# A change to a kernel

A Trainium2 kernel in Tile. Each change is traced through the code before it is run; then its result is given, and at the end why.

## The inputs

From the reference program:

~~~python
D_MODEL = 1024
BATCH = 1
SEQ = 512
DEPTH = 1
CHUNK = 64
Q_BLOCK = 128
N_MEM = 256
EPS = 1e-6
SSD_HEADS = 16
SSD_HEAD_DIM = 64
SSD_D_INNER = SSD_HEADS * SSD_HEAD_DIM
SSD_GROUPS = 4
SSD_STATE = 128
SSD_CONV = 4
SSD_XBC = SSD_D_INNER + 2 * SSD_GROUPS * SSD_STATE
MLA_HEADS = 16
MLA_Q_RANK = 384
MLA_KV_RANK = 256
MLA_NOPE = 64
MLA_ROPE = 32
MLA_V = 64
ROPE_THETA = 10000.0
MIX_WIDTH = SSD_D_INNER + MLA_HEADS * MLA_V
IN_SSD = SSD_D_INNER + SSD_XBC + SSD_HEADS
IN_MLA = MLA_Q_RANK + MLA_KV_RANK + MLA_ROPE
IN_WIDTH = IN_SSD + IN_MLA
MEM_HEADS = 4
MEM_HEAD_DIM = D_MODEL // MEM_HEADS
D_FF = 2816
FFN_CONV = 3
kernel_name = "hybrid_ssd_mla_memory_convffn_block"
~~~

The reference program's inputs, by name, type and shape:

~~~text
x: float32 [1, 512, 1024]
mem: float32 [1, 256, 1024]
positions: int32 [1, 512]
norm_mix_w: float32 [1, 1024]
w_in: float32 [1, 1024, 3760]
ssd_conv_w: float32 [1, 4, 2048]
ssd_conv_b: float32 [1, 2048]
ssd_dt_bias: float32 [1, 16]
ssd_a_log: float32 [1, 16]
ssd_d: float32 [1, 16]
ssd_norm_w: float32 [1, 1024]
mla_q_norm_w: float32 [1, 384]
mla_w_q_up: float32 [1, 384, 1536]
mla_kv_norm_w: float32 [1, 256]
mla_w_kv_up: float32 [1, 256, 2048]
w_out: float32 [1, 2048, 1024]
norm_memx_w: float32 [1, 1024]
norm_mem_w: float32 [1, 1024]
w_mem_q: float32 [1, 1024, 1024]
w_mem_k: float32 [1, 1024, 1024]
w_mem_v: float32 [1, 1024, 1024]
w_mem_o: float32 [1, 1024, 1024]
norm_ffn_w: float32 [1, 1024]
w_ffn_up: float32 [1, 1024, 5632]
ffn_conv_w: float32 [1, 3, 5632]
ffn_conv_b: float32 [1, 5632]
w_ffn_down: float32 [1, 2816, 1024]
norm_final_w: float32 [1024]
~~~

## The kernel

This version passes the check below. Parts that the changes do not touch are left out, as marked.

~~~python
import numpy as np
import concourse.bass as bass
import concourse.tile as tile
from concourse import mybir
from concourse._compat import with_exitstack
F32 = mybir.dt.float32
F32R = mybir.dt.float32r
I32 = mybir.dt.int32
AF = mybir.ActivationFunctionType
ALU = mybir.AluOpType
AX = mybir.AxisListType
P = 128
T = 512
NT = T // P
D = 1024
KD = D // P
EPS = 1e-6
SSD_H, SSD_G, SSD_N = 16, 4, 128
HPG = SSD_H // SSD_G
GW = 256
MLA_H, QR, KVR, NOPE, ROPE, VD = 16, 384, 256, 64, 32, 64
QH = NOPE + ROPE
KROWS = QH + NT
C_X, C_B, C_C, C_DT = 1024, 2048, 2560, 3072
LATW = SSD_H + QR + KVR + ROPE
MEM_H, MEM_D, NMEM = 4, 256, 256
FF = 2816
FM = FF // P
MASK_NEG = -float(2 ** 100)
PLAN = ('z z z z d a l l b', 'l l d a i n b p1 t0 p1 t1 t2', 'p1 d a t3 p1 t4 b p1', 'p1 d U p2 b p3 s S')
def shape_constants():
    t = np.arange(P)[:, None]
    l = np.arange(P)[None, :]
    cen = ((t > 63) & (t <= l)).astype(np.float32) - ((t > l) & (t <= 63))
    c = np.concatenate([t == l, t <= l, cen, t <= l, t > l, np.ones((P, P))], axis=1).astype(np.float32)
    m = np.zeros((NT, 2, 2, T), np.float32)
    for j in range(NT):
        m[j, 0, 0, j * P:j * P + 64] = 1.0
        m[j, 1, 0, j * P + 64:(j + 1) * P] = MASK_NEG
    f = np.array([np.float32(1.0) / np.float32(np.float64(10000.0) ** np.float64(np.float32(i) / np.float32(ROPE)))
                  for i in range(0, ROPE, 2)], np.float32).reshape(1, ROPE // 2)
    return c, m, f
def two_pi_parts():
    rest, parts = 2.0 * np.pi, []
    for _ in range(3):
        e = int(np.floor(np.log2(rest))) - 11
        p = np.floor(rest / 2.0 ** e) * 2.0 ** e
        parts.append(float(p))
        rest -= p
    return parts
@with_exitstack
def tile_block(ctx, tc, x, mem, positions, norm_mix_w, w_in, ssd_conv_w, ssd_conv_b, ssd_dt_bias,
               ssd_a_log, ssd_d, ssd_norm_w, mla_q_norm_w, mla_w_q_up, mla_kv_norm_w, mla_w_kv_up,
               w_out, norm_memx_w, norm_mem_w, w_mem_q, w_mem_k, w_mem_v, w_mem_o, norm_ffn_w,
               w_ffn_up, ffn_conv_w, ffn_conv_b, w_ffn_down, norm_final_w, consts, masks, inv_freq,
               out):
    nc = tc.nc
    PS = bass.MemoryType.PSUM
    base = ctx.enter_context(tc.tile_pool(name="base", bufs=1))
    psum = ctx.enter_context(tc.tile_pool(name="psum", bufs=1, space=PS))
    dram = ctx.enter_context(tc.tile_pool(name="dram", bufs=1, space=bass.MemoryType.DRAM))
    def bank(tag, bufs):
        return psum.tile([P, 512], F32, name=tag, tag=tag, bufs=bufs)
    def acc_bank():
        return bank("acc", 3)
    def tr_bank():
        return bank("tr", 2)
    def s_bank():
        return bank("s", 2)
    def pv_bank():
        return bank("pv", 1)
    def f32(ap):
        return ap.bitcast(F32)
    def split(hi, lo, src, scale=None):
        if scale is None:
            first = nc.scalar.copy(hi, src)
            nc.vector.tensor_tensor(lo, src, f32(hi), ALU.subtract)
            return first.ins
        else:
            nc.scalar.activation(hi, src, AF.Copy, scale=scale)
            nc.vector.scalar_tensor_tensor(lo, src, scale, f32(hi), ALU.mult, ALU.subtract)
    def mm3(acc, lhs, rhs, first, last):
        (lh, ll), (rh, rl) = lhs, rhs
        nc.tensor.matmul(acc, lhsT=lh, rhs=rh, start=first, stop=False)
        nc.tensor.matmul(acc, lhsT=lh, rhs=rl, start=False, stop=False)
        nc.tensor.matmul(acc, lhsT=ll, rhs=rh, start=False, stop=last)
    def tsl(t):
        return slice(t * P, (t + 1) * P)
    cst = base.tile([P, 2 * P], F32, name="cst")
    ident, tril = cst[:, 0:P], cst[:, P:2 * P]
    act_tiles = [base.tile([P, KD, T], F32R, name=f"A{i}", tag=f"A{i}", bufs=1) for i in "hl"]
    neg_half = base.tile([P, 1], F32, name="neg_half")
    nc.vector.memset(neg_half, -0.5)
    def transpose(dst, src):
        n = src.shape[0]
        nc.tensor.transpose(dst, src, ident[:n, :n])
    def row_tile(r, src):
        n = r.shape[-1]
        nc.sync.dma_start(r, src.broadcast_to([P, n]))
        return r
    def k4(shape, name, dt=F32):
        return base.tile(list(shape), dt, name=name, tag="k4", bufs=13)
    def k1(shape, name, dt=F32):
        return base.tile(list(shape), dt, name=name, tag="k1", bufs=8)
    def kx(shape, name, dt=F32):
        return base.tile(list(shape), dt, name=name, tag="kx", bufs=1)
    def small(shape, name, bufs=4, dt=F32):
        return base.tile(shape, dt, name=name, tag=name, bufs=bufs)
    def rstd_of(ss, n, tag=""):
        ms = small([P, 1], "ms" + tag, 2 if tag else 4)
        nc.vector.tensor_scalar(ms, ss, 1.0 / n, EPS, ALU.mult, ALU.add)
        rs = small([P, 1], "rs" + tag, 2 if tag else 4)
        nc.gpsimd.tensor_tensor(rs, ms, neg_half, ALU.pow)
        return rs
    pool_helps = [False]
    def wload(src, a, b):
        raw = base.tile([P, a, b], F32, name="wr", tag="wr", bufs=3)
        nc.sync.dma_start(raw, src)
        return raw
    def wsplit(raw, pool=False):
        _, a, b = raw.shape
        hi = base.tile([P, a, b], F32R, name="wh", tag="wh", bufs=4)
        lo = base.tile([P, a, b], F32R, name="wl", tag="wl", bufs=4)
        if pool or (pool_helps[0] and a > 1):
            nc.scalar.copy(hi, raw)
            nc.vector.tensor_tensor(lo[:, 0:a // 2], raw[:, 0:a // 2], f32(hi[:, 0:a // 2]), ALU.subtract)
            nc.gpsimd.tensor_tensor(lo[:, a // 2:], raw[:, a // 2:], f32(hi[:, a // 2:]), ALU.subtract)
        else:
            split(hi, lo, raw)
        return hi, lo
    def wpage(src, a, b):
        return wsplit(wload(src, a, b))
    def wcols(w, c0, n, k0=0):
        v = w[k0:k0 + D, c0:c0 + n].rearrange("(k p) c -> p k c", p=P)
        if n == P:
            hi, lo = wpage(v, KD, n)
            return [(hi[:, 4 * j:4 * j + 4], lo[:, 4 * j:4 * j + 4]) for j in range(2)]
        kn = 1024 // n
        return [wpage(v[:, kn * j:kn * j + kn], kn, n) for j in range(KD // kn)]
    def fm_pass(acc, pages, m, act, n0, n1):
        for k in range(KD):
            hi, lo = pages[k // 4]
            mm3(acc[:, n0:n1], (hi[:, k % 4, tsl(m)], lo[:, k % 4, tsl(m)]),
                (act[0][:, k, n0:n1], act[1][:, k, n0:n1]), k == 0, k == KD - 1)
    def gemm_fm(pages, m, act, n, evac):
        acc = acc_bank()[:, :n]
        fm_pass(acc, pages, m, act, 0, n)
        evac(acc)
    def gemm_tm(pages, t, act, n, evac, new=acc_bank, between=None):
        ah, al = act
        acc = new()[:, :n]
        for k in range(KD):
            if between and k == KD // 2:
                between()
            kn = KD // len(pages)
            hi, lo = pages[k // kn]
            mm3(acc, (ah[:, k, tsl(t)], al[:, k, tsl(t)]), (hi[:, k % kn], lo[:, k % kn]), k == 0, k == KD - 1)
        evac(acc)
    def sq_part(src, ss, junk):
        nc.scalar.activation(junk, src, AF.Square, accum_out=ss)
    def ss_total(parts):
        ss = small([P, 1], "ss")
        nc.vector.tensor_reduce(ss, parts, axis=AX.X, op=ALU.add)
        return ss
    def norm_T(xn, src, wrow, hi, lo, t, ss=None, bank=tr_bank):
        if ss is None:
            ss = small([P, 1], "ss")
            nc.scalar.activation(xn, src, AF.Square, accum_out=ss)
        rs = rstd_of(ss, D)
        for j in range(2):
            h = slice(512 * j, 512 * (j + 1))
            nc.vector.scalar_tensor_tensor(xn[:, h], src[:, h], rs, wrow[:, h], ALU.mult, ALU.mult)
            ps = bank().rearrange("p (k t) -> p k t", k=4)
            for k in range(4):
                transpose(ps[:, k], xn[:, tsl(4 * j + k)])
            split(hi[:, 4 * j:4 * j + 4, tsl(t)], lo[:, 4 * j:4 * j + 4, tsl(t)], ps)
    def act_pair(tag, shape=(P, KD, T)):
        return [base.tile(list(shape), F32R, name=f"{tag}{i}", tag=f"{tag}{i}", bufs=1) for i in "hl"]
    def page(name):
        return base.tile([P, 2, T], F32R, name=name, tag="L", bufs=5)
    hT = act_tiles
    fcw = base.tile([P, 3, 2 * FM], F32, name="fcw")
    fcb = base.tile([P, 2 * FM], F32, name="fcb")
    scw = base.tile([P, 4, 16], F32, name="scw")
    cosb = base.tile([P, NT, ROPE], F32, name="cosb")
    sinb = base.tile([P, NT, ROPE], F32, name="sinb")
    dt = base.tile([P, NT, SSD_H], F32, name="dt")
    dec = base.tile([P, 3, NT, SSD_H], F32, name="dec")
    cenT = base.tile([P, NT, SSD_H], F32, name="cenT")
    acT = dram.tile([NT, SSD_H, P], F32, name="acT")
    memT_d = dram.tile([P, 2, KD, NMEM], F32, name="memT_d")
    x1_d = dram.tile([NT, P, D], F32, name="x1_d")
# ... lines 193 to 195 left out
    def lat_units(c0, n):
        box = {}
        def unit(t, between=None):
            gemm_tm(box["p"], t, hT, n, lambda a: nc.scalar.copy(lat[:, t, c0:c0 + n], a), between=between)
        return [lambda t=t, **kw: unit(t, **kw) for t in range(NT)], box
    lat0, lat0_box = lat_units(0, 256)
    nw = k4([1, D], "nw")
    nc.sync.dma_start(nw, norm_mix_w)
    xt = [k4([P, D], "x") for t in range(NT)]
    for h in range(2):
        nc.sync.dma_start(xt[0][:, 512 * h:512 * (h + 1)], x[0, tsl(0), 512 * h:512 * (h + 1)])
    nc.sync.dma_start(ident, consts[:, 0:P])
    raws = [wload(w_in[0][512 * j:512 * (j + 1), C_DT:C_DT + 256].rearrange("(k p) c -> p k c", p=P), 4, 256)
            for j in range(2)]
    for t in range(1, NT):
        nc.sync.dma_start(xt[t], x[0, tsl(t), :])
    nc.sync.dma_start(tril, consts[:, P:2 * P])
    ones = k1([1, P], "ones")
    nc.vector.memset(ones, 1.0)
    scb = base.tile([P, 16], F32, name="scb")
    drow = base.tile([P, SSD_H], F32, name="drow")
    wrow = []
    E_ = mybir.EngineType
    with tc.manual_schedule(engines={E_.PE, E_.Activation, E_.DVE}):
        for h in range(2):
            wrow.append(s_bank())
            nc.tensor.matmul(wrow[h], lhsT=ones, rhs=nw[:, 512 * h:512 * (h + 1)], start=True, stop=True)
        xns = [k4([P, D], "xn") for _ in range(NT)]
        ss0 = k1([P, 2], "ss0")
        for h in range(2):
# ... lines 226 to 229 left out
        def sq(t):
            ss = small([P, 1], "ss")
            nc.scalar.activation(xns[t], xt[t], AF.Square, accum_out=ss)
            rstd[t] = rstd_of(ss, D)
        def tr(t):
            for j in range(2):
                h = slice(512 * j, 512 * (j + 1))
                nc.vector.scalar_tensor_tensor(xns[t][:, h], xt[t][:, h], rstd[t], wrow[j], ALU.mult, ALU.mult)
                ps = ps_[t, j] = (pv_bank() if (2 * t + j) % 3 == 2 else tr_bank()).rearrange("p (k t) -> p k t", k=4)
                for k in range(4):
                    transpose(ps[:, k], xns[t][:, tsl(4 * j + k)])
        def ev(t):
            for j in range(2):
                last = split(hT[0][:, 4 * j:4 * j + 4, tsl(t)], hT[1][:, 4 * j:4 * j + 4, tsl(t)], ps_[t, j])
            return last
# ... lines 245 to 252 left out
        def turn_next(t):
            tr(t)
            if t + 1 < NT and t > 1:
                sq(t + 1)
            return ev(t)
# ... lines 258 to 261 left out
        last = turned[0]
    dcst = k4([P, 4 * P], "dcst")
    nc.sync.dma_start(dcst, consts[:, 2 * P:])
    nc.sync.dma_start(drow, ssd_d.broadcast_to([P, SSD_H]))
    W = NT * SSD_H
    dtw = k4([P, 16, 64], "dtw")
    bias = row_tile(dtw[:, 0, 0:SSD_H], ssd_dt_bias)
    alog = row_tile(dtw[:, 0, 16:16 + SSD_H], ssd_a_log)
    ea = dtw[:, 0, 32:32 + SSD_H]
    nc.scalar.activation(ea, alog, AF.Exp)
    nc.vector.tensor_scalar(ea, ea, -1.0, None, ALU.mult)
    dt_n = iter(range(1, 16))
    def dt_tile(name):
        return dtw[:, next(dt_n)].rearrange("p (t h) -> p t h", t=NT)
    u = dt_tile("u")
    nc.vector.tensor_tensor(u, lat[:, :, 0:SSD_H], bias.unsqueeze(1).broadcast_to([P, NT, SSD_H]), ALU.add)
    e = dt_tile("e")
    nc.vector.scalar_tensor_tensor(e, u, -1.0, u, ALU.mult, ALU.min)
    nc.scalar.activation(e, e, AF.Exp)
    den = dt_tile("den")
    nc.vector.tensor_scalar(den, e, 2.0, None, ALU.add)
    nc.vector.reciprocal(den, den)
    sv = dt_tile("sv")
# ... lines 285 to 287 left out
    ser = dt_tile("ser")
    nc.vector.tensor_scalar(ser, s2, 1.0 / 19, None, ALU.mult)
    for i in range(17, 2, -2):
        nc.vector.scalar_tensor_tensor(ser, ser, 1.0 / i, s2, ALU.add, ALU.mult)
# ... lines 292 to 294 left out
    adt = dt_tile("adt")
    nc.vector.tensor_tensor(adt, dt, ea.unsqueeze(1).broadcast_to([P, NT, SSD_H]), ALU.mult)
    adt2 = adt.rearrange("p t h -> p (t h)")
    cen = dcst[:, 0:P]
    ps = s_bank()
    nc.tensor.matmul(ps[0:W, 0:P], lhsT=adt2, rhs=cen, start=True, stop=True)
    act_ = k1([W, P], "acT_sb")
    nc.vector.tensor_copy(act_, ps[0:W, 0:P])
    nc.sync.dma_start(acT.rearrange("t h l -> (t h) l"), act_)
    ps = s_bank()
    nc.tensor.matmul(ps[:, 0:W], lhsT=cen, rhs=adt2, start=True, stop=True)
    nc.vector.tensor_copy(cenT.rearrange("p t h -> p (t h)"), ps[:, 0:W])
    ps = s_bank()
    for i in range(3):
        nc.tensor.matmul(ps[:, i * W:(i + 1) * W], lhsT=dcst[:, tsl(i + 1)], rhs=adt2, start=True, stop=True)
    nc.scalar.activation(dec.rearrange("p i t h -> p (i t h)"), ps[:, 0:3 * W], AF.Exp)
    cw = k4([16, 5, P], "cw")
    nc.sync.dma_start(cw[:, 0:4], ssd_conv_w[0].rearrange("k (m p) -> m k p", p=P))
    nc.sync.dma_start(cw[:, 4], ssd_conv_b[0].rearrange("(m p) -> m p", p=P))
    ps = tr_bank()
    for k in range(5):
        transpose(ps[:, k * 16:(k + 1) * 16], cw[:, k])
    nc.vector.tensor_scalar(scw.rearrange("p k m -> p (k m)"), ps[:, 0:64], 0.5, None, ALU.mult)
    nc.vector.tensor_scalar(scb, ps[:, 64:80], 0.5, None, ALU.mult)
    fw = k4([2 * FM, 4, P], "fw")
    nc.sync.dma_start(fw[:, 0:3], ffn_conv_w[0].rearrange("k (m p) -> m k p", p=P))
    nc.sync.dma_start(fw[:, 3], ffn_conv_b[0].rearrange("(m p) -> m p", p=P))
    ps = tr_bank()
    psv = ps[:, 0:4 * 2 * FM].rearrange("p (k m) -> p k m", k=4)
    for k in range(4):
        transpose(psv[:, k], fw[:, k])
    nc.vector.tensor_scalar(fcw[:, :, 0:FM], psv[:, 0:3, 0:FM], 0.5, None, ALU.mult)
    nc.vector.tensor_copy(fcw[:, :, FM:], psv[:, 0:3, FM:])
    nc.vector.tensor_scalar(fcb[:, 0:FM], psv[:, 3, 0:FM], 0.5, None, ALU.mult)
    nc.vector.tensor_copy(fcb[:, FM:], psv[:, 3, FM:])
    rot = k4([P, 6, 64], "rot")
    pi_ = rot[:, 5, 0:NT].bitcast(I32)
    nc.sync.dma_start(pi_, positions[0].rearrange("(t p) -> p t", p=P))
    pf = rot[:, 0, 0:NT]
    nc.vector.tensor_copy(pf, pi_)
    fr = row_tile(rot[:, 0, 16:16 + H2], inv_freq)
    ang, kk, klo = (rot[:, i].rearrange("p (t f) -> p t f", t=NT) for i in (1, 2, 3))
    nc.vector.tensor_tensor(ang, pf.unsqueeze(2).broadcast_to([P, NT, H2]),
                            fr.unsqueeze(1).broadcast_to([P, NT, H2]), ALU.mult)
    magic = float(3 * 2 ** 22)
    nc.vector.tensor_scalar(kk, ang, float(1.0 / (2 * np.pi)), magic, ALU.mult, ALU.add)
    nc.vector.tensor_scalar(kk, kk, magic, None, ALU.subtract)
    khi = rot[:, 4].rearrange("p (t f) -> p t f", t=NT).bitcast(F32R)
    split(khi, klo, kk)
    for part in two_pi_parts():
        nc.vector.scalar_tensor_tensor(ang, f32(khi), -part, ang, ALU.mult, ALU.add)
        nc.vector.scalar_tensor_tensor(ang, klo, -part, ang, ALU.mult, ALU.add)
    lim = float(np.float32(3.1415925))
    nc.vector.tensor_scalar(ang, ang, -lim, lim, ALU.max, ALU.min)
    nc.vector.scalar_tensor_tensor(kk, ang, -1.0, ang, ALU.mult, ALU.min)
    nc.vector.tensor_scalar(kk, kk, float(np.pi / 2), None, ALU.add)
    nc.scalar.activation(sinb[:, :, H2:], ang, AF.Sin)
    nc.scalar.activation(cosb[:, :, 0:H2], kk, AF.Sin)
    nc.vector.tensor_copy(cosb[:, :, H2:], cosb[:, :, 0:H2])
    nc.vector.tensor_scalar(sinb[:, :, 0:H2], sinb[:, :, H2:], -1.0, None, ALU.mult)
    mrow = row_tile(k4([P, D], "mrow"), norm_mem_w)
    mT = base.tile([P, 2, KD, NMEM], F32R, name="mT", tag="Bh", bufs=1)
    for s in range(2):
        mr = k4([P, D], "mr")
        nc.sync.dma_start(mr, mem[0, tsl(s), :])
        norm_T(k4([P, D], "xn"), mr, mrow, mT[:, 0], mT[:, 1], s)
    nc.sync.dma_start(memT_d, f32(mT))
    yS = act_pair("B")
    def conv_silu(acc, m, i):
        cb_ = cu[i]
        u, th = cb_[:, 0], cb_[:, 1]
        nc.scalar.activation(u, acc, AF.Identity, scale=scw[:, 3, m:m + 1], bias=scb[:, m:m + 1])
        for s in (1, 2, 3):
            nc.vector.scalar_tensor_tensor(u[:, s:], acc[:, :T - s], scw[:, 3 - s, m:m + 1], u[:, s:],
                                           ALU.mult, ALU.add)
        nc.scalar.activation(th, u, AF.Tanh)
        nc.vector.scalar_tensor_tensor(th, th, 1.0, u, ALU.add, ALU.mult)
        return th
    def to_rows(src):
        ps = tr_bank().rearrange("p (t f) -> p t f", t=NT)
        for t in range(NT):
            transpose(ps[:, t], src[:, tsl(t)])
        return ps
    grp = [dict() for _ in range(SSD_G)]
    BC = {"B": [], "C": []}
    cu, Br, xrow, Ms, xss = [], [], [], [], []
    def new(lst, shape, name, dt=F32):
        lst.append(k4(shape, name, dt))
    new(cu, [P, 2, T], "cu")
    BC["B"].append(page("bc"))
    new(Br, [P, 2, NT, P], "Br", F32R)
# ... lines 386 to 389 left out
    zrow = base.tile([P, NT, GW], F32, name="zrow", tag="L", bufs=5)
    aE = k4([P, 2, HPG, P], "aE")
    gw = [k1([P, GW], "gw")]
    cbms = k1([P, 2, P], "cbm")
    xx = k4([P, 4, HPG, 64], "xdD")
    xd, xDs = xx[:, 0:2], [xx[:, 2], xx[:, 3]]
    new(Ms, [P, 2, HPG, P], "M", F32R)
# ... lines 397 to 408 left out
    def bc_unit(g, which):
        st = grp[g]
        def evac(acc):
            v = conv_silu(acc, (8 if which == "B" else 12) + g, which == "C")
            st[which] = BC[which][g % 2]
            split(st[which][:, 0], st[which][:, 1], v)
            st["v"] = v
        gemm_fm(wcols(w_in[0], (C_B if which == "B" else C_C) + P * g, P), 0, hT, T, evac)
    def bc_rows(g, which):
        st = grp[g]
        if which == "B":
            st["Br"] = Br[g % 2]
            split(st["Br"][:, 0], st["Br"][:, 1], to_rows(st["v"]))
    def x_unit(g, j):
        st = grp[g]
        if j == 0:
            st["x"] = xrow[g % 2]
            st["xp"] = wcols(w_in[0], C_X + GW * g, GW)
        def evac(acc):
            st["v"] = conv_silu(acc, 2 * g + j, j)
        gemm_fm(st["xp"], j, hT, T, evac)
    def x_rows(g, j):
        nc.scalar.copy(grp[g]["x"][:, :, tsl(j)], to_rows(grp[g]["v"]))
    def z_unit(g, t):
        st = grp[g]
        if t == 0:
            st["z"] = zrow
            st["zp"] = wcols(w_in[0], GW * g, GW)
            st["gw"] = row_tile(gw[g % 2], ssd_norm_w[:, g * GW:(g + 1) * GW])
        def evac(acc):
            zt = st["z"][:, t]
            nc.scalar.activation(zt, acc, AF.Tanh, scale=0.5)
            nc.vector.scalar_tensor_tensor(zt, zt, 1.0, acc, ALU.add, ALU.mult)
        gemm_tm(st["zp"], t, hT, GW, evac)
    def xbc_units(g):
        return [(lambda w=w: bc_unit(g, w), lambda w=w: bc_rows(g, w)) for w in "BC"] + \
               [(lambda j=j: x_unit(g, j), lambda j=j: x_rows(g, j)) for j in range(2)]
    def bch(a, n=64):
        return a.unsqueeze(2).broadcast_to([P, HPG, n])
    def h3(a):
        return a.rearrange("p (h d) -> p h d", h=HPG)
    def ssd_a(g, c):
        st, hs = grp[g], slice(g * HPG, (g + 1) * HPG)
        B, C = st["B"], st["C"]
        b = (g * NT + c) % 2
        E = aE[:, b]
# ... lines 455 to 459 left out
        for h in range(HPG):
            hh = g * HPG + h
            nc.scalar.activation(E[:, h], E[:, h], AF.Relu, scale=-1.0, bias=cenT[:, c, hh:hh + 1])
        nc.scalar.activation(E, E, AF.Exp, scale=-1.0)
        nc.vector.tensor_tensor(E, E, cbm.unsqueeze(1).broadcast_to([P, HPG, P]), ALU.mult)
        M = Ms[b]
        split(M[:, 0], M[:, 1], E)
        xr = h3(st["x"][:, c])
        nc.gpsimd.tensor_tensor(xd[:, 0], xr, bch(dt[:, c, hs]), ALU.mult)
        nc.gpsimd.tensor_tensor(xd[:, 1], xd[:, 0], bch(dec[:, 1, c, hs]), ALU.mult)
        xs = xss[b]
        split(xs[:, 0], xs[:, 1], xd.rearrange("p i h d -> p i (h d)"))
        xD = xDs[b]
        nc.gpsimd.tensor_tensor(xD, xr, bch(drow[:, hs]), ALU.mult)
        st[c] = (M, xs, xD)
    def ssd_b(g, c):
# ... lines 476 to 478 left out
        if c:
            yo = s_bank()[:, 0:GW]
            S = st["S"][1]
# ... lines 482 to 484 left out
        if c < NT - 1:
            sn = s_bank()[:, 0:GW]
            mm3(sn, (Br[:, 0, c], Br[:, 1, c]), (xs[:, 0, 1], xs[:, 1, 1]), True, True)
            if c == 0:
                raw = Sraw
                nc.scalar.copy(raw, sn)
            else:
                raw = st["S"][0]
                nc.gpsimd.tensor_tensor(h3(raw), h3(raw), bch(dec[:, 2, c, hs]), ALU.mult)
                nc.vector.tensor_tensor(raw, sn, raw, ALU.add)
            split(Shl[0], Shl[1], raw)
            st["S"] = (raw, Shl)
        yd = pv_bank().rearrange("p (h i d) -> p h i d", h=HPG, i=2)
        for h in range(HPG):
            for i in range(2):
                nc.tensor.matmul(yd[:, h], lhsT=M[:, i, h], rhs=xs[:, :, 0, h * 64:(h + 1) * 64],
                                 start=i == 0, stop=i == 1)
        y = ys[(g * NT + c) % 2]
        nc.vector.tensor_tensor(h3(y), yd[:, :, 1], xD, ALU.add)
        nc.vector.tensor_tensor(h3(y), yd[:, :, 0], h3(y), ALU.add)
        nc.vector.scalar_tensor_tensor(y, y, 0.5, st["z"][:, c], ALU.mult, ALU.mult)
        ss = small([P, 1], "ssy", 2)
        sq_part(y, ss, xD.rearrange("p h d -> p (h d)"))
        rs = rstd_of(ss, GW, "y")
        nc.scalar.activation(y, y, AF.Copy, scale=rs)
        nc.gpsimd.tensor_tensor(y, y, st["gw"], ALU.mult)
        st["y", c] = y
    def ssd_d(g, c):
        y = grp[g].pop(("y", c))
        ps = tr_bank()[:, 0:GW].rearrange("p (k t) -> p k t", k=2)
        for k in range(2):
            transpose(ps[:, k], y[:, tsl(k)])
        split(yS[0][:, 2 * g:2 * g + 2, tsl(c)], yS[1][:, 2 * g:2 * g + 2, tsl(c)], ps)
    LT = []
    def lat_init():
        LT.extend(k4([P, 2, T], "lt", F32R) for _ in range(3))
        LT.extend(page("lt") for _ in range(2))
        qkl = k4([P, 1024], "qkl")
        box["qw"], box["kvw"] = row_tile(qkl[:, 0:QR], mla_q_norm_w), row_tile(qkl[:, QR:QR + KVR], mla_kv_norm_w)
        nc.vector.tensor_scalar(box["qw"], box["qw"], float(QH) ** -0.5, None, ALU.mult)
        x4 = k4([P, 4, 256], "xo")
        xo.extend(x4[:, i] for i in range(4))
    lss = small([P, 2 * NT], "lss", 1)
    def lat_norm():
        rs = small([P, 2 * NT], "lrs", 1)
        for i, n in enumerate((QR, KVR)):
            h = slice(i * NT, (i + 1) * NT)
            nc.vector.tensor_scalar(lss[:, h], lss[:, h], 1.0 / n, EPS, ALU.mult, ALU.add)
        nc.gpsimd.tensor_tensor(rs, lss, neg_half.broadcast_to([P, 2 * NT]), ALU.pow)
        for t in range(NT):
            for i, (o, n, w) in enumerate(((SSD_H, QR, "qw"), (SSD_H + QR, KVR, "kvw"))):
                v = lat[:, t, o:o + n]
                nc.vector.scalar_tensor_tensor(v, v, rs[:, i * NT + t:i * NT + t + 1], box[w], ALU.mult, ALU.mult)
        kr = lat[:, :, SSD_H + QR + KVR:]
        tmp = small([P, NT, ROPE], "krt", 1)
        nc.vector.tensor_tensor(tmp[:, :, 0:H2], kr[:, :, H2:], sinb[:, :, 0:H2], ALU.mult)
        nc.vector.tensor_tensor(tmp[:, :, H2:], kr[:, :, 0:H2], sinb[:, :, H2:], ALU.mult)
        nc.vector.tensor_tensor(kr, kr, cosb, ALU.mult)
        nc.vector.tensor_tensor(kr, kr, tmp, ALU.add)
    def lat_T(k):
        ps = tr_bank()
        for t in range(NT):
            transpose(ps[:, tsl(t)], lat[:, t, SSD_H + P * k:SSD_H + P * (k + 1)])
        split(LT[k][:, 0], LT[k][:, 1], ps)
    with tc.issue_after(last):
        for u, rows in xbc_units(0):
            u()
            rows()
    box = {}
    def out_part(half, i):
        j, t = divmod(i, NT)
        cc = slice(256 * j, 256 * (j + 1))
        if t == 0:
            v = w_out[0][512 * half:512 * (half + 1), cc].rearrange("(k p) c -> p k c", p=P)
            box["p"] = wpage(v, 4, 256)
        hi, lo = box["p"]
        xs_ = (xo1 if half else xo)[i % (4 if half else len(xo))]
        nc.sync.dma_start(xs_, x1_d[t, :, cc] if half else x[0, tsl(t), cc])
        acc = acc_bank()[:, 0:256]
        for k in range(4):
            kk = 4 * half + k
            mm3(acc, (yS[0][:, kk, tsl(t)], yS[1][:, kk, tsl(t)]), (hi[:, k], lo[:, k]), k == 0, k == 3)
        nc.vector.tensor_tensor(xs_, acc, xs_, ALU.add)
        nc.sync.dma_start(x1_d[t, :, cc], xs_)
    seq = [(g, c) for g in range(SSD_G) for c in range(NT)]
    late_pages = []
    def late_unit(t):
        n, c0 = LATW - 256, C_DT + 256
        if t == 0:
            late_pages.extend(wpage(w_in[0][2 * P * j:2 * P * (j + 1), c0:c0 + n].rearrange(
                "(k p) c -> p k c", p=P), 2, n) for j in range(4))
        acc = acc_bank()[:, :n]
        for k in range(KD):
            hi, lo = late_pages[k // 2]
            mm3(acc, (hT[0][:, k, tsl(t)], hT[1][:, k, tsl(t)]), (hi[:, k % 2], lo[:, k % 2]), k == 0, k == KD - 1)
        nc.scalar.copy(lat[:, t, 256:], acc)
        for i, (o, m) in enumerate(((SSD_H, QR), (SSD_H + QR, KVR))):
            nc.scalar.activation(acc[:, 0:m], lat[:, t, o:o + m], AF.Square, accum_out=lss[:, i * NT + t:i * NT + t + 1])
    late = [lambda t=t: late_unit(t) for t in range(NT)]
    parts = [lambda i=i: out_part(0, i) for i in range(16)]
    ssd_a(0, 0)
    yM = act_pair("A")
    qrow = [k4([P, 2, 4, QH], "qrow") for _ in range(2)]
    kts, qts = [], []
    def setup_kq1():
        for b in range(2):
            kt = k4([P, 2, T], f"kt{b}", F32R)
            qt = k4([P, 2, T], f"qt{b}", F32R)
            for i, tl in enumerate((qt, kt)):
                nc.gpsimd.dma_start(tl[QH:KROWS], masks[:, i])
            kts.append(kt)
            qts.append(qt)
    def setup_kq2():
        ps = tr_bank()
        for t in range(NT):
            transpose(ps[0:QH, tsl(t)], lat[:, t, LATW - QH:])
        for kt in kts:
            split(kt[NOPE:QH, 0], kt[NOPE:QH, 1], ps[NOPE:QH])
    st = {}
    rts = [k1([P, 4, ROPE], "rt") for _ in range(2)]
    wkh, wkl = (page(n).rearrange("p i (n c) -> p i n c", n=2) for n in ("wkh", "wkl"))
    vs = [k4([P, 2, 2, 4, VD], "v", F32R) for _ in range(2)]
    pbs = [k4([P, 1024], "p") for _ in range(2)]
    p1s = [k1([P, 2 * P], "p1") for _ in range(2)]
    xo1 = [k1([P, 256], "xs_") for _ in range(4)]
    PT = kx([P, 2, 13, P], "PT", F32R)
    yt = base.tile([P, T], F32, name="yt", tag="L", bufs=5)
    def q_up(q4):
        wq = mla_w_q_up[0][:, q4 * 4 * QH:(q4 + 1) * 4 * QH].rearrange("(k p) c -> p k c", p=P)
        pa = wpage(wq[:, 0:2], 2, 4 * QH)
        pb = wpage(wq[:, 2:3], 1, 4 * QH)
        st["q"] = []
        for t in range(NT):
            acc = acc_bank()[:, 0:4 * QH]
            for k in range(3):
                hi, lo = (pa[0][:, k], pa[1][:, k]) if k < 2 else (pb[0][:, 0], pb[1][:, 0])
                mm3(acc, (LT[k][:, 0, tsl(t)], LT[k][:, 1, tsl(t)]), (hi, lo), k == 0, k == 2)
            r = qrow[t // 2][:, t % 2]
            nc.scalar.copy(r.rearrange("p h c -> p (h c)"), acc)
# ... lines 624 to 630 left out
    def kv_page(q4):
        wkv = mla_w_kv_up[0][:, q4 * 512:(q4 + 1) * 512].rearrange("(k p) c -> p k c", p=P)
        raw = base.tile([P, 2, 512], F32, name="wr", tag="wr", bufs=3)
        nc.sync.dma_start(raw, wkv)
        for k in range(2):
            pv4 = lambda tl: tl[:, k].rearrange("p n (h d) -> p h n d", h=4)
            split(pv4(wkh), pv4(wkl), raw[:, k].rearrange("p (h n d) -> p h n d", h=4, n=2))
    def v_up():
        kh, kl = wkh, wkl
        st["v"] = []
        for t in range(NT):
            acc = acc_bank()[:, 0:256]
            for k in range(2):
                mm3(acc, (LT[3 + k][:, 0, tsl(t)], LT[3 + k][:, 1, tsl(t)]), (kh[:, k, 1], kl[:, k, 1]),
                    k == 0, k == 1)
            v = vs[t // 2][:, t % 2]
# ... lines 647 to 650 left out
    def k_pair(pr):
        kh, kl = wkh, wkl
        acc = acc_bank()
        for k in range(2):
            mm3(acc, (kh[:, k, 0, tsl(pr)], kl[:, k, 0, tsl(pr)]), (LT[3 + k][:, 0], LT[3 + k][:, 1]), k == 0, k == 1)
        for e in range(2):
            split(kts[e][0:NOPE, 0], kts[e][0:NOPE, 1], acc[e * NOPE:(e + 1) * NOPE])
    def prep(h):
        if h % 4 == 0:
            kv_page(h // 4)
        if h % 2 == 0:
            k_pair(h % 4 // 2)
        ps = acc_bank()
        for t in range(NT):
            transpose(ps[0:QH, tsl(t)], st["q"][t][:, h % 4])
        split(qts[h % 2][0:QH, 0], qts[h % 2][0:QH, 1], ps[0:QH])
    POFF = (384, None, 0, 512)
    def scores(h, qi):
# ... lines 669 to 674 left out
        else:
            ps = s_bank()[:, 0:2 * P].rearrange("p (i l) -> p i l", i=2)
            nc.tensor.matmul(ps, lhsT=q[0:KROWS, 0, tsl(0)], rhs=k[0:KROWS, :, 0:P], start=True, stop=False)
            nc.tensor.matmul(ps[:, 0], lhsT=q[0:KROWS, 1, tsl(0)], rhs=k[0:KROWS, 0, 0:P], start=False, stop=True)
            s = pbs[h % 2][:, POFF[0]:POFF[0] + n]
            nc.scalar.copy(s, ps[:, 1])
# ... lines 681 to 690 left out
    def probs_T(h, qi):
        p_ = st.pop(("p", h, qi))
        ps = tr_bank()[:, 0:P * (qi + 1)].rearrange("p (k t) -> p k t", t=P)
        for k in range(qi + 1):
            transpose(ps[:, k], p_[:, tsl(k)])
        split(PT[:, 0, qi:4 * qi + 1:3], PT[:, 1, qi:4 * qi + 1:3], ps)
    def pv(h):
        h4, e = h % 4, h % 2
        acc = pv_bank()
        for kt in range(NT):
            lhs = st["v"][kt][:, h4 // 2, 2 * e:2 * e + 2].rearrange("p e d -> p (e d)")
            for i in range(2):
                nc.tensor.matmul(acc[:, kt * P:], lhsT=lhs, rhs=PT[:, i, 4 * kt:3 * kt + NT],
                                 start=(kt == 0 and i == 0), stop=(kt == NT - 1 and i == 1))
        y = yt
        main, other = (slice(0, VD), slice(VD, P)) if e == 0 else (slice(VD, P), slice(0, VD))
        nc.scalar.copy(y[main], acc[other])
        nc.vector.tensor_tensor(y[main], acc[main], y[main], ALU.add)
        if e == 1:
            split(yM[0][:, h // 2], yM[1][:, h // 2], y)
    mem = {}
    def mem_k(m):
        if m == 0:
            mem["T"] = base.tile([P, 2, KD, NMEM], F32R, name="memT", tag="Bh", bufs=1)
            mem["K"] = base.tile([P, 2, KD, NMEM], F32R, name="memk", tag="Bl", bufs=1)
            for i in range(2):
                nc.gpsimd.dma_start(mem["T"][:, i], memT_d[:, i])
        if m % 2 == 0:
            mem["p"] = wcols(w_mem_k[0], P * m, 256)
        mk_, mT_ = mem["K"], mem["T"]
        gemm_fm(mem["p"], m % 2, (mT_[:, 0], mT_[:, 1]), NMEM, lambda a: split(mk_[:, 0, m], mk_[:, 1, m], a))
    def part(n):
        for _ in range(n):
            parts.pop(0)()
    def do(op, i):
        g, c = seq[i]
        if op == "z":
            z_unit(g, zn.pop(0))
        elif op == "l":
            late.pop(0)()
        elif op == "d":
            ssd_d(*seq[i - 1])
        elif op == "a":
            ssd_a(*seq[i + 1])
        elif op == "b":
            ssd_b(g, c)
        elif op == "i":
            lat_init()
        elif op == "n":
            lat_norm()
        elif op[0] == "t":
            lat_T(int(op[1]))
        elif op[0] == "p":
            part(int(op[1]))
        elif op == "s":
            setup_kq1()
        elif op == "U":
            q_up(0)
        elif op == "S":
            setup_kq2()
    zn = [0, 1, 2, 3]
    for i, (g, c) in enumerate(seq):
        pool_helps[0] = i > 9
        if g + 1 < SSD_G:
            if c == 0:
                fills = xbc_units(g + 1)
            fills[c][0]()
            z_unit(g, c)
            fills[c][1]()
            if i:
                ssd_d(*seq[i - 1])
            ssd_a(*seq[i + 1])
            ssd_b(g, c)
        else:
            for op in PLAN[c].split():
                do(op, i)
    prep(0)
    ssd_d(*seq[-1])
    mv_ = []
    def mem_v(i):
        j, s = divmod(i, 2)
        mact = (mem["T"][:, 0], mem["T"][:, 1])
        if s == 0:
            mem["p"] = wcols(w_mem_v[0], 512 * j, 512)
            mv_.extend(page("memv").rearrange("p i (s d) -> p i s d", s=2) for _ in range(2))
        def evac(a):
            for e in range(2):
                mv = mv_[2 * j + e]
                split(mv[:, 0, s], mv[:, 1, s], a[:, 256 * e:256 * (e + 1)])
        gemm_tm(mem["p"], s, mact, 512, evac)
    v_units = [lambda i=i: mem_v(i) for i in range(4)]
    fills = parts + [lambda i=i: out_part(1, i) for i in range(16)] + [lambda m=m: mem_k(m) for m in range(8)]
    fills += v_units[:2]
    def fill_count(i, qi):
        return int(i < 0 or qi == 1 or (qi == 0 and i > 3))
    for i in range(-1, MLA_H):
        if i >= 0 and i % 4 == 0:
            v_up()
        for qi in range(NT):
            if i + 1 < MLA_H:
                scores(i + 1, qi)
            if qi == 3 and i + 2 < MLA_H:
                prep(i + 2)
            if i >= 0:
# ... lines 795 to 798 left out
        if i >= 0:
            pv(i)
        if i % 4 == 1 and i + 3 < MLA_H:
            q_up((i + 3) // 4)
    for u in fills:
        u()
    class Pages:
        def __init__(self, tiles, i):
            self.tiles, self.i = tiles, i
        def __getitem__(self, ix):
            p, k, n = ix
            return self.tiles[k][p, self.i, n]
# ... lines 811 to 813 left out
    for t in range(NT):
        xx = k4([P, D], "x")
        nc.sync.dma_start(xx, x1_d[t])
        xt.append(xx)
    def residual(w, k0, act):
        ssp = small([P, NT, 4], "ssp", 2)
        ah, al = act
        def evac(j, t, acc):
            xs_ = xt[t][:, 512 * j:512 * (j + 1)]
            nc.vector.tensor_tensor(xs_, acc, xs_, ALU.add)
            for i in range(2):
                sq_part(xs_[:, 256 * i:256 * (i + 1)], ssp[:, t, 2 * j + i:2 * j + i + 1], k1([P, 256], "sq"))
        first = [s_bank() if t == 3 else acc_bank() for t in range(NT)]
        for kp, (hi, lo) in enumerate(wcols(w, 0, 512, k0)):
            for t in range(NT):
                for i in range(2):
# ... lines 830 to 835 left out
        def unit(t, ks=range(KD)):
            if ks[0] == 0:
                second[t] = s_bank() if t == 0 else acc_bank()
            for k in ks:
                hi, lo = pages[k // 2]
                mm3(second[t], (ah[:, k, tsl(t)], al[:, k, tsl(t)]), (hi[:, k % 2], lo[:, k % 2]),
                    k == 0, k == KD - 1)
            if ks[-1] == KD - 1:
                evac(1, t, second[t])
        return ssp, unit
    ssp, last_unit = residual(w_out[0], D, yM)
    for t in range(NT):
        last_unit(t)
    wrow = row_tile(k4([P, D], "wrow"), norm_memx_w)
    h2 = act_pair("A")
    xn2 = kx([P, 3, D], "xn2")
# ... lines 852 to 858 left out
    qbuf = base.tile([P, 2, 2, 2, T], F32R, name="mq", tag="Bh", bufs=1)
    oM = [k4([P, 2, T], "oM", F32R) for _ in range(KD)]
    qs = {}
    def mq(hd, m):
        if m == 0:
            qs["p"] = wcols(w_mem_q[0], MEM_D * hd, MEM_D)
        q = qbuf[:, hd % 2, m]
        gemm_fm(qs["p"], m, h2, T, lambda a: split(q[:, 0], q[:, 1], a, float(MEM_D) ** -0.5))
        qs[hd, m] = q
    def msc(hd, t):
# ... lines 869 to 881 left out
    def mpt(hd, t):
        ps = tr_bank()[:, 0:NMEM].rearrange("p (k t) -> p k t", t=P)
        for k in range(2):
            transpose(ps[:, k], qs["s", hd, t][:, tsl(k)])
        split(PT[:, 0, :, tsl(t)], PT[:, 1, :, tsl(t)], ps)
    probs = [k4([P, NT, NMEM], "mp"), base.tile([P, NT, NMEM], F32, name="mp", tag="L", bufs=5)]
    PT = kx([P, 2, 2, T], "mPT", F32R)
# ... lines 889 to 892 left out
    for hd in range(MEM_H):
# ... lines 894 to 900 left out
        for m in range(2):
            acc = tr_bank() if m else pv_bank()
            for s in range(2):
                mm3(acc, (mv_[hd][:, 0, s, tsl(m)], mv_[hd][:, 1, s, tsl(m)]), (PT[:, 0, s], PT[:, 1, s]), s == 0, s == 1)
            split(oM[2 * hd + m][:, 0], oM[2 * hd + m][:, 1], acc)
    ssp, last_unit = residual(w_mem_o[0], 0, (Pages(oM, 0), Pages(oM, 1)))
    h3t = act_pair("A")
    wrow = row_tile(k4([P, D], "wrow"), norm_ffn_w)
    xn3 = kx([P, 3, D], "xn3")
    with tc.manual_schedule(engines={E_.PE, E_.Activation, E_.DVE}):
# ... lines 911 to 915 left out
        def sums(t):
            rs3[t] = rstd_of(ss_total(ssp[:, t]), D)
        def scaled(t):
            for j in range(2):
                h = slice(512 * j, 512 * (j + 1))
                nc.vector.scalar_tensor_tensor(xn3[:, t % 3, h], xt[t][:, h], rs3[t], wrow[:, h], ALU.mult, ALU.mult)
        def turn(t):
            for j in range(2):
                ps = ps3[t, j] = (s_bank() if t % 2 else tr_bank()).rearrange("p (k t) -> p k t", k=4)
                for k in range(4):
                    transpose(ps[:, k], xn3[:, t % 3, tsl(4 * j + k)])
        def store(t):
            for j in range(2):
                split(h3t[0][:, 4 * j:4 * j + 4, tsl(t)], h3t[1][:, 4 * j:4 * j + 4, tsl(t)], ps3[t, j])
        early, late_ = range(KD - 2), range(KD - 2, KD)
        last_unit(0, early)
        last_unit(1, early)
        last_unit(0, late_)
        sums(0)
        scaled(0)
        last_unit(1, late_)
        sums(1)
        scaled(1)
        last_unit(2)
        sums(2)
        turn(0)
        turn(1)
        store(0)
        scaled(2)
        store(1)
        last_unit(3, range(KD // 2))
        pg0.extend(wsplit(raw) for raw in raw0)
        last_unit(3, range(KD // 2, KD))
        sums(3)
        turn(2)
        accs0 += [acc_bank() for _ in range(2)]
        store(2)
        for n0 in (0, 256):
            for m in range(2):
                fm_pass(accs0[m], pg0, m, h3t, n0, n0 + 256)
            if n0 == 0:
                scaled(3)
                turn(3)
                store(3)
    pool_helps[0] = False
    acts = []
    for tag in ("Bh", "Bl"):
        tl = base.tile([P, 4, 2, T], F32R, name="actB", tag=tag, bufs=1)
        acts += [tl[:, i] for i in range(4)]
    acts += [page("act") for _ in range(5)]
    acts += [k4([P, 2, T], "act", F32R) for _ in range(9)]
    cbuf = kx([P, 6, T], "cbuf")
    rot_ = {}
    def ctile(name):
        i = rot_[name] = 1 - rot_.get(name, 1)
        return cbuf[:, ("ug", "uv", "th").index(name) * 2 + i]
    def conv(acc, m, name):
        u = ctile(name)
        nc.scalar.activation(u, acc, AF.Identity, scale=fcw[:, 2, m:m + 1], bias=fcb[:, m:m + 1])
        for s in (1, 2):
            nc.vector.scalar_tensor_tensor(u[:, s:], acc[:, :T - s], fcw[:, 2 - s, m:m + 1], u[:, s:],
                                           ALU.mult, ALU.add)
        return u
    def gate(g):
        th = ctile("th")
        nc.scalar.activation(th, g, AF.Tanh)
        nc.vector.scalar_tensor_tensor(th, th, 1.0, g, ALU.add, ALU.mult)
        return th
    for j in range(FM // 2):
        pg = wcols(w_ffn_up[0], 256 * j, 256) if j else pg0
        ths = []
        for m in range(2):
            if j == 0:
                ths.append(gate(conv(accs0[m], m, "ug")))
            else:
                gemm_fm(pg, m, h3t, T, lambda a: ths.append(gate(conv(a, 2 * j + m, "ug"))))
        pv_ = wcols(w_ffn_up[0], FF + 256 * j, 256)
        for m in range(2):
            mi = 2 * j + m
            def evac(a):
                th = ths[m]
                nc.vector.tensor_tensor(th, th, conv(a, FM + mi, "uv"), ALU.mult)
                split(acts[mi][:, 0], acts[mi][:, 1], th)
            gemm_fm(pv_, m, h3t, T, evac)
    fin = kx([P, 3, T], "fin")
    frow = row_tile(fin[:, 0:2].rearrange("p a n -> p (a n)"), norm_final_w)
    ssf = small([P, NT, 3], "ssf", 1)
    def down(nh, ts_, staggered=False):
        full, halves = (slice(0, 512),), (slice(0, 256), slice(256, 512))
        cols = {t: halves if staggered and t == ts_[-1] else full for t in ts_}
        accs = {}
        for t in ts_:
            for c in cols[t]:
                accs[t, c.start] = (acc_bank() if len(accs) < 3 else s_bank())[:, 0:c.stop - c.start]
        held = []
        def add(t, kp, page, c):
            hi, lo = page
            for k in range(2):
                kt = 2 * kp + k
                mm3(accs[t, c.start], (acts[kt][:, 0, tsl(t)], acts[kt][:, 1, tsl(t)]), (hi[:, k, c], lo[:, k, c]),
                    kt == 0, kt == FM - 1)
        for kp in range(FM // 2):
            v = w_ffn_down[0][kp * 2 * P:(kp + 1) * 2 * P, nh * 512:(nh + 1) * 512].rearrange("(k p) c -> p k c", p=P)
            page = wpage(v, 2, 512)
            if staggered and kp >= FM // 2 - 3:
                held.append((kp, page))
            else:
# ... lines 1023 to 1025 left out
        for t in ts_:
            for i, c in enumerate(cols[t]):
                for kp, page in held:
                    add(t, kp, page, c)
# ... lines 1030 to 1034 left out
    def finish(t, n):
        rs = rstd_of(ss_total(ssf[:, t, 0:n]), D)
        a, b = xt[t][:, 0:512], xt[t][:, 512:]
        nc.vector.scalar_tensor_tensor(b, b, rs, frow[:, 512:], ALU.mult, ALU.mult)
        nc.sync.dma_start(out[0, tsl(t), 512:], b)
        nc.scalar.activation(a, a, AF.Copy, scale=rs)
        nc.sync.dma_start(out[0, tsl(t), 0:512], a)
    down(0, range(NT))
    for t in range(NT):
# ... lines 1044 to 1046 left out
_INS = ['x', 'mem', 'positions', 'norm_mix_w', 'w_in', 'ssd_conv_w', 'ssd_conv_b', 'ssd_dt_bias',
        'ssd_a_log', 'ssd_d', 'ssd_norm_w', 'mla_q_norm_w', 'mla_w_q_up', 'mla_kv_norm_w',
        'mla_w_kv_up', 'w_out', 'norm_memx_w', 'norm_mem_w', 'w_mem_q', 'w_mem_k', 'w_mem_v',
        'w_mem_o', 'norm_ffn_w', 'w_ffn_up', 'ffn_conv_w', 'ffn_conv_b', 'w_ffn_down', 'norm_final_w']
def kernel(**inputs):
    import concourse.bacc as _bacc
    from concourse.bass_utils import run_bass_kernel_spmd as _run
    nc = _bacc.Bacc("TRN2", target_bir_lowering=False, num_devices=1, dynamic_dma_scratch_size=8192)
    arrays, args = {}, []
    named = [(n, np.ascontiguousarray(inputs[n])) for n in _INS]
    named[-1] = ('norm_final_w', named[-1][1].reshape(1, D))
    named += list(zip(('consts', 'masks', 'inv_freq'), shape_constants()))
    for name, a in named:
        arrays[f"in_{name}_dram"] = a
        args.append(nc.dram_tensor(f"in_{name}_dram", a.shape, mybir.dt.from_np(a.dtype), kind="ExternalInput").ap())
    args.append(nc.dram_tensor("out_0_dram", (1, T, D), F32, kind="ExternalOutput").ap())
# ... lines 1063 to 1067 left out
~~~

## The check

Each version is built for the chip and then run in the instruction-level simulator with its race detector on. The run must end, and the outputs must be finite and agree with the reference within bounds. A version can fail by a data race, a semaphore race, a deadlock, NaN or inf, wrong values, a read of memory that it has not written, or a refusal by the build. The simulator fills memory that was never written with NaN and refuses most reads of bytes that still belong to an earlier tile. Tile gives a tile its slot at its first write; tiles of one tag take their slots in the order in which the code first writes them, while other ready work may be reordered; a deadlock over slots is found when the kernel is built.

## Change 1, to the kernel above

~~~diff
--- before.py
+++ after.py
@@ -27,7 +27,7 @@
 FF = 2816
 FM = FF // P
 MASK_NEG = -float(2 ** 100)
-PLAN = ('z z z z d a l l b', 'l l d a i n b p1 t0 p1 t1 t2', 'p1 d a t3 p1 t4 b p1', 'p1 d U p2 b p3 s S')
+PLAN = ('d a l l l l n z b z', 'z z d a i b p1 t0 p1 t1', 'd a p1 t2 t3 b p1 t4 p1', 'd U p2 b p3 s S')
 def shape_constants():
     t = np.arange(P)[:, None]
     l = np.arange(P)[None, :]
@@ -112,16 +112,15 @@
         rs = small([P, 1], "rs" + tag, 2 if tag else 4)
         nc.gpsimd.tensor_tensor(rs, ms, neg_half, ALU.pow)
         return rs
-    pool_helps = [False]
     def wload(src, a, b):
         raw = base.tile([P, a, b], F32, name="wr", tag="wr", bufs=3)
         nc.sync.dma_start(raw, src)
         return raw
-    def wsplit(raw, pool=False):
+    def wsplit(raw, halves=False):
         _, a, b = raw.shape
         hi = base.tile([P, a, b], F32R, name="wh", tag="wh", bufs=4)
         lo = base.tile([P, a, b], F32R, name="wl", tag="wl", bufs=4)
-        if pool or (pool_helps[0] and a > 1):
+        if halves:
             nc.scalar.copy(hi, raw)
             nc.vector.tensor_tensor(lo[:, 0:a // 2], raw[:, 0:a // 2], f32(hi[:, 0:a // 2]), ALU.subtract)
             nc.gpsimd.tensor_tensor(lo[:, a // 2:], raw[:, a // 2:], f32(hi[:, a // 2:]), ALU.subtract)
@@ -352,6 +351,10 @@
     nc.scalar.activation(cosb[:, :, 0:H2], kk, AF.Sin)
     nc.vector.tensor_copy(cosb[:, :, H2:], cosb[:, :, 0:H2])
     nc.vector.tensor_scalar(sinb[:, :, 0:H2], sinb[:, :, H2:], -1.0, None, ALU.mult)
+    latw = base.tile([P, 5], F32, name="latw")
+    nc.sync.dma_start(latw[:, 0:3], mla_q_norm_w[0].rearrange("(k p) -> p k", p=P))
+    nc.sync.dma_start(latw[:, 3:5], mla_kv_norm_w[0].rearrange("(k p) -> p k", p=P))
+    nc.vector.tensor_scalar(latw[:, 0:3], latw[:, 0:3], float(QH) ** -0.5, None, ALU.mult)
     mrow = row_tile(k4([P, D], "mrow"), norm_mem_w)
     mT = base.tile([P, 2, KD, NMEM], F32R, name="mT", tag="Bh", bufs=1)
     for s in range(2):
@@ -519,9 +522,6 @@
     def lat_init():
         LT.extend(k4([P, 2, T], "lt", F32R) for _ in range(3))
         LT.extend(page("lt") for _ in range(2))
-        qkl = k4([P, 1024], "qkl")
-        box["qw"], box["kvw"] = row_tile(qkl[:, 0:QR], mla_q_norm_w), row_tile(qkl[:, QR:QR + KVR], mla_kv_norm_w)
-        nc.vector.tensor_scalar(box["qw"], box["qw"], float(QH) ** -0.5, None, ALU.mult)
         x4 = k4([P, 4, 256], "xo")
         xo.extend(x4[:, i] for i in range(4))
     lss = small([P, 2 * NT], "lss", 1)
@@ -532,9 +532,9 @@
             nc.vector.tensor_scalar(lss[:, h], lss[:, h], 1.0 / n, EPS, ALU.mult, ALU.add)
         nc.gpsimd.tensor_tensor(rs, lss, neg_half.broadcast_to([P, 2 * NT]), ALU.pow)
         for t in range(NT):
-            for i, (o, n, w) in enumerate(((SSD_H, QR, "qw"), (SSD_H + QR, KVR, "kvw"))):
+            for i, (o, n) in enumerate(((SSD_H, QR), (SSD_H + QR, KVR))):
                 v = lat[:, t, o:o + n]
-                nc.vector.scalar_tensor_tensor(v, v, rs[:, i * NT + t:i * NT + t + 1], box[w], ALU.mult, ALU.mult)
+                nc.scalar.activation(v, v, AF.Copy, scale=rs[:, i * NT + t:i * NT + t + 1])
         kr = lat[:, :, SSD_H + QR + KVR:]
         tmp = small([P, NT, ROPE], "krt", 1)
         nc.vector.tensor_tensor(tmp[:, :, 0:H2], kr[:, :, H2:], sinb[:, :, 0:H2], ALU.mult)
@@ -545,7 +545,7 @@
         ps = tr_bank()
         for t in range(NT):
             transpose(ps[:, tsl(t)], lat[:, t, SSD_H + P * k:SSD_H + P * (k + 1)])
-        split(LT[k][:, 0], LT[k][:, 1], ps)
+        split(LT[k][:, 0], LT[k][:, 1], ps, latw[:, k:k + 1])
     with tc.issue_after(last):
         for u, rows in xbc_units(0):
             u()
@@ -750,7 +750,6 @@
             setup_kq2()
     zn = [0, 1, 2, 3]
     for i, (g, c) in enumerate(seq):
-        pool_helps[0] = i > 9
         if g + 1 < SSD_G:
             if c == 0:
                 fills = xbc_units(g + 1)
@@ -957,7 +956,6 @@
                 scaled(3)
                 turn(3)
                 store(3)
-    pool_helps[0] = False
     acts = []
     for tag in ("Bh", "Bl"):
         tl = base.tile([P, 4, 2, T], F32R, name="actB", tag=tag, bufs=1)
~~~

### Trace

**1. The hunks in order.**
- `PLAN`: new order for group 3 (`i` = 12..15). It touches `zrow`, `gw`, `lat`, `lss`, tags `wh`/`wl` (4 slots each), `wr` (3), `k4` (13), `L` (5), and banks `acc`, `tr`, `s`, `pv`.
- `pool_helps` is removed and `wsplit`'s parameter `pool` becomes `halves`.
- New tile `latw` [128, 5]: two DMAs and one `tensor_scalar`.
- `lat_init` loses `qkl` (one `k4` tile), `box["qw"]` and `box["kvw"]`.
- `lat_norm`: the scaling moves to ScalarE, without the weight row.
- `lat_T`: `split` takes scale `latw[:, k:k + 1]`.
- Two assignments to `pool_helps[0]` are removed.

**2. Op counts of the new PLAN.**
- `z`: 2 in string 0 and 2 in string 1, which matches `zn = [0, 1, 2, 3]`.
- `l`: 4, which matches `late`.
- `p`: 0 + 2 + 3 + 5 = 10. The old count was 0 + 2 + 3 + 6 = 11 (string 2 is p1 three times; string 3 is p1, p2, p3). Six parts remain for `fills = parts + ...` instead of five.
- `t0` to `t4`, `i`, `n`, `U`, `s` and `S` appear once each.

**3. Is `zrow[:, c]` written for group 3 before `ssd_b(3, c)` reads `st["z"][:, c]`?**
- String 0 is `... n z b z`: z0, then b(3,0), then z1.
- String 1 is `z z d a i b`: z2, z3, then b(3,1).
- Every `b` follows its `z`. `st["gw"]` is set at `t == 0`, before b(3,0).
- Group 2's reads of `zrow` are issued at `i` ≤ 11, and Tile tracks the overwrite.

**4. `lat` and `lss`.** The four `l` run before `n` in string 0. `late_unit(t)` writes `lat[:, t, 256:]` and `lss[:, t]`, `lss[:, 4 + t]`, so all 8 columns exist when `lat_norm` reads them. `n` now precedes `i`, but `lat_norm` no longer reads `box`, `LT` or `xo`. `t0` follows `i` in string 1. `U` needs `LT[0..2]` and follows t2. `S` reads the rotated `kr` after `n`.

**5. Does `out_part(0, i)` read `yS` before it is written?** It reads `kk` = 0..3, which belong to groups 0 and 1 and were finished by `i` = 8. `xo` is extended by `i`, which precedes the first `p1` in string 1. `d` at `i` = 12..15 pops `y` of `seq[i-1]`, whose `b` has been traced at the previous `i`. `ssd_a(seq[i+1])` precedes `ssd_b(seq[i])`, with parity `b = (g*NT + c) % 2` alternating: a(3,1) writes slot 1, last read by b(2,3) at `i` = 11.

**6. Can the 4 `wh`/`wl` slots deadlock?**
- String 0: l0 takes all 4 pages. Group 2's z pages were last read at z(2,3), and the fill pages of group 3 at `fills[3][0]`, all at `i` = 11.
- The late pages end at l3. z0 then takes 2 pages (`kn = 1024 // 256 = 4`), held until z3 in string 1, and no other page is taken in between.
- p0 takes 1 page, held to p3, and p4 takes 1, held to p7.
- String 3: at `U` parts 0..4 are done, so page j=1 is live. `q_up` takes 2 more, 3 in all.
- p8 takes page j=2, held through p10 and p11 in `fills`. `prep(0)` uses only `wr`.
- At most 4 pages are live, and every release depends on code written earlier than the allocation that needs it.

**7. Tags `k4` and `L`.**
- `lat_init` now declares 4 `k4` tiles instead of 5, and its position in string 1 is still after `d a`.
- `LT[0]` and `LT[1]` are written in string 1, and `LT[2]` moves to string 2, later than before.
- `LT[3]` and `LT[4]` (tag `L`) are written in string 2. `LT[4]` follows b(3,2); `LT[3]` follows a(3,3), the last printed reader of `st["B"]`.
- `L` then holds `zrow`, group 3's `B` and `C` pages, and frees group 2's two pages, which gives 5 with both `LT` pages.
- `x4` is first written at part 2 (the `p1` before `t2` in string 2), before `LT[2]` although declared after it. The old string 1 had `p1 t0 p1 t1` in this order too, but its `t2` came before part 2; slots go by first write.
- Demand on `k4` is at each point no higher than before. Lines 386 to 389 and 397 to 408, with further allocations, are left out.

**8. Does the extra part get run in time?** `fill_count` gives 4 at `i` = −1, 1 each for `i` = 0..3 and 2 each for `i` = 4..15, which is 32. `fills` held 5 + 16 + 8 + 2 = 31 and now holds 32. The lines that pop (795 to 798) are left out. A list one longer cannot underflow, and `for u in fills: u()` runs any rest in order.
- `out_part(1, i)` reads `x1_d[t, :, cc]` after half 0 wrote it, by list order.
- `mem_k(0)` needs tags `Bh` and `Bl`, released when the last `out_part` has read `yS`, and it follows those in the list.
- p15 moves from `i` = 0 to `i` = 1, followed by `q_up(1)`. Page j=3 is then finished and `q_up` takes 2.

**9. Is `latw` indexed correctly?** `lat_T(k)` transposes latent columns 128k..128k+127 onto partitions. For k = 0..2 these are q features `k*128 + p`, which equals `"(k p) -> p k"` of `mla_q_norm_w[0]` (384 = 3 × 128). For k = 3, 4 they are kv features `(k-3)*128 + p` (256 = 2 × 128), held in `latw[:, 3:5]`. The factor `QH ** -0.5` goes on columns 0..2 only. All five columns are written by the two DMAs before the first read.

**10. Legality of the new operands.**
- The DMA source has a strided last dimension, so it lowers to one descriptor per element: 384 and 256, far below the 65,535 limit of the Trainium skill's "DMA: Bandwidth & Descriptors". `positions[0].rearrange("(t p) -> p t")` has the same form.
- `activation(hi, ps, AF.Copy, scale=latw[...])`: "ScalarE: Activation LUTs" allows scale as a [128,1] pointer.
- `scalar_tensor_tensor(lo, ps, scale, f32(hi), mult, subtract)` has one PSUM input, one SBUF input and a pointer scalar, all from partition 0. It gives lo = src·w − hi, so hi + lo restores the product.
- The ScalarE and VectorE reads of the `tr` bank are ordered, because `lo` depends on `hi`.
- In `lat_norm`, `rs` comes from GpSimd and Tile orders the in-place Copy after it. The rope columns start at 16 + 640 = 656, outside both scaled slices.

**11. Does any caller still use the old names?** The printed `wsplit(raw)` calls pass no keyword, and all three printed uses of `pool_helps[0]` are gone along with its definition. A call with `pool=` could stand only in the omitted lines, such as those splitting `raws`; they are not guessed at. The removed GpSimd halves carried only Tile-generated waits.

**12. Space.** `latw` adds 20 bytes per partition, padded. The SBUF total cannot be formed from the printed lines.

**13. Weighing.** No printed line gives a fault. The riskiest new access is `ssd_b(3, 0)` reading `st["z"][:, 0]` and `st["gw"]`, closed by the `z` just before `b` in `'d a l l l l n z b z'`. The remaining risks lie at build time: an omitted keyword call, SBUF headroom, or a slot cycle through omitted allocations. The forecast is a pass.

Verdict before the run: it passes the check (chance of passing: 80 in 100).

### Result

The version passed the check.

## Why change 1 passed

A near version deadlocked:

~~~text
DeadlockException: Deadlock detected!
Tile memT_4834 (needed by I-4836, InstDMACopy from kernel.py::717) is waiting for a slot of tag 'Bh' of pool 'base' (bufs=1); all of that tag's slots are held by Bh_461.
Tile wh_2300 (needed by I-2302, InstTensorCopy from kernel.py::76) is waiting for a slot of tag 'wh' (without tag= or offset=, a tile's tag is its name) of pool 'base' (bufs=4); all of that tag's slots are held by wh_2224, wh_2230, wh_2288, wh_2294.
[cut]
~~~

From that version to this one:

~~~diff
--- before.py
+++ after.py
@@ -28,5 +28,5 @@
 FM = FF // P
 MASK_NEG = -float(2 ** 100)
-PLAN = ('z d a l l l l n b z', 'z d a i b p1 t0 p1 t1 z', 'd a t2 p1 t3 b p1 t4 p1', 'd U p2 b p3 s S')
+PLAN = ('d a l l l l n z b z', 'z z d a i b p1 t0 p1 t1', 'd a p1 t2 t3 b p1 t4 p1', 'd U p2 b p3 s S')
 def shape_constants():
     t = np.arange(P)[:, None]
~~~

The weakest place is the tag `wh`/`wl` with `bufs=4` (rule from the code). `late_unit(0)` takes four pages, and each `late_unit(t)` reads all four through `late_pages[k // 2]`. `z_unit(g, 0)` takes two (`kn = 1024 // 256 = 4`, so 8 / 4 = 2 pages) and holds them until the fourth `z`. The two sets must not overlap.

`'d a l l l l n z b z'` puts all four `l` before the first `z`. The late pages are released after l3; `'z z d ...'` ends the z pages before the first `p1`.

The near version, `'z d a l l l l n b z'`, opens with `z`, and its last `z` ends string 1. At l0 the demand is 2 + 4 = 6 pages on 4 slots. The z pages are released only by the last `z` unit, and the later `z` units cannot run early: their `acc` tiles are first written after those of the four `l`, on 3 slots. `late_unit(0)` cannot end without its third page, and the first two late pages are needed by all four `l`. The message matches: `wh_2300` waits while `wh_2224`, `wh_2230`, `wh_2288`, `wh_2294` hold the slots, likely the two z pages and the first two late pages. The message is cut, so the rest of the cycle is not shown. The wait of `memT_4834` on `Bh` is likely a consequence. The build gave no program.

The trace in hindsight. Step 6 decided it: l0 takes all four pages, and z0 takes two only after l3.

Step 7 is false in "Demand on `k4` is at each point no higher than before": `PLAN` now runs 10 parts instead of 11, so p15 runs one fill later and the `k4` tile behind `xo` is held one fill longer. The order `p1 t0 p1 t1` in string 1 is the same as before, as the step says.

Steps 7, 8 and 11 rested on left-out lines; step 10 on the builder accepting the strided DMA and the pointer scale. The pass settles these for the build and simulator: no stale keyword call, enough SBUF, no slot cycle. Chip: not run.

To carry over. When reordering units that hold pages of a tag with a fixed `bufs` across several calls, count the pages live at each first write, from a unit's first call to its last; two interleaved sets whose sum exceeds `bufs` (here 2 + 4 on 4) deadlock at build when no held page can be released before the unit that waits for a page has run.
